# A change to a kernel

A Trainium2 kernel in raw Bass. Each change is traced through the code before it is run; then its result is given, and at the end why.

## The inputs

From the reference program:

~~~python
D_MODEL = 2048
BATCH = 1
SEQ = 512
DEPTH = 1
CHUNK = 64
HEAD_DIM = 128
SWA_Q_HEADS = 8
SWA_KV_HEADS = 2
SWA_GROUP = SWA_Q_HEADS // SWA_KV_HEADS
WINDOW = 128
WINDOW_CHUNKS = WINDOW // CHUNK
FOX_HEADS = 8
Q_BLOCK = 128
ROPE_THETA = 10000.0
D_FF = ((8 * D_MODEL // 3 + 255) // 256) * 256
EPS = 1e-6
NEG_INF = -1e30
SWA_Q_W = SWA_Q_HEADS * HEAD_DIM
SWA_KV_W = SWA_KV_HEADS * HEAD_DIM
FOX_W = FOX_HEADS * HEAD_DIM
IN_WIDTHS = (SWA_Q_W, SWA_KV_W, SWA_KV_W, FOX_W, FOX_W, FOX_W, FOX_HEADS, D_MODEL, D_MODEL)
IN_TOTAL = sum(IN_WIDTHS)
kernel_name = 'hybrid_swa_sink_fox_swiglu_adaln_block'
_drawn_inputs = setup_inputs
def setup_inputs(seed: int = 0) -> dict:
    key = jax.random.key(seed)
    ks = jax.random.split(key, 20)
    L, D = DEPTH, D_MODEL
    def nrm(k, shape, scale):
        return jax.random.normal(k, shape, jnp.float32) * scale
    return {
        'x': nrm(ks[0], (BATCH, SEQ, D), 1.0),
        'c': nrm(ks[1], (BATCH, D), 1.0),
        'w_ada': nrm(ks[2], (L, D, 6 * D), 0.5 * D ** -0.5),
        'b_ada': nrm(ks[3], (L, 6 * D), 0.01),
        'norm1_w': 1.0 + nrm(ks[4], (L, D), 0.02),
        'w_in': nrm(ks[5], (L, D, IN_TOTAL), D ** -0.5),
        'b_forget': 1.0 + nrm(ks[6], (L, FOX_HEADS), 0.5),
        'swa_q_norm_w': 1.0 + nrm(ks[7], (L, HEAD_DIM), 0.02),
        'swa_k_norm_w': 1.0 + nrm(ks[8], (L, HEAD_DIM), 0.02),
        'swa_sinks': nrm(ks[9], (L, SWA_Q_HEADS), 0.5),
        'fox_q_norm_w': 1.0 + nrm(ks[10], (L, HEAD_DIM), 0.02),
        'fox_k_norm_w': 1.0 + nrm(ks[11], (L, HEAD_DIM), 0.02),
        'w_o_swa': nrm(ks[12], (L, SWA_Q_W, D), SWA_Q_W ** -0.5),
        'w_o_fox': nrm(ks[13], (L, FOX_W, D), FOX_W ** -0.5),
        'w_out': nrm(ks[14], (L, D, D), D ** -0.5),
        'norm2_w': 1.0 + nrm(ks[15], (L, D), 0.02),
        'w_ffn_in': nrm(ks[16], (L, D, 2 * D_FF), D ** -0.5),
        'w_ffn_out': nrm(ks[17], (L, D_FF, D), D_FF ** -0.5),
    }
def setup_inputs(seed=0):
    import zlib
    import numpy as np
    out = dict(_drawn_inputs(seed))
    spreads = {}
    factors = {'b_ada': 5.848,
     'norm1_w': 8.0,
     'swa_q_norm_w': 8.0,
     'swa_k_norm_w': 8.0,
     'swa_sinks': 8.0,
     'fox_q_norm_w': 8.0,
     'fox_k_norm_w': 8.0,
     'norm2_w': 8.0}
    for name, (base, spread) in spreads.items():
        noise = np.random.default_rng([zlib.crc32(name.encode()), seed]).standard_normal(out[name].shape)
        drawn = base * np.exp(spread * noise) if base else spread * noise
        out[name] = __import__('jax').numpy.asarray(drawn.astype(out[name].dtype))
    for name, factor in factors.items():
        out[name] = (out[name] * factor).astype(out[name].dtype)
    return out
~~~

## The kernel

This version passes the check below. Parts that the changes do not touch are left out, as marked.

~~~python
from contextlib import ExitStack
import numpy as np
import concourse.bass as bass
from concourse import mybir
P = 128
ALU = mybir.AluOpType
ACT = mybir.ActivationFunctionType
F32 = mybir.dt.float32
F32R = mybir.dt.float32r
D = 2048
S = 512
TB = S // P
KD = D // P
# ... lines 14 to 30 left out
IN_TOTAL = G0 + 2 * D
UK = 4
UN = 2 * P
RING = 4
# ... lines 35 to 42 stand in the diff
A_R, A_N, A_I = F_R, 8, HQ
B_R, B_N, B_I = A_R + A_N * A_I, 8, HQ
B_LAST = 4
C_R, C_N, C_I = B_R + B_N * (B_I - 1) + B_LAST, 4, D // UN
D_R, D_N, D_I = C_R + C_N * C_I, 8, D // UN // 2
E_R = D_R + D_N * D_I
STEP = KD // UK
# ... lines 50 to 56 left out
HB = 2 * P
# ... lines 58 to 83 left out
assert sum(CHUNKS) == FG and CHUNKS[0] == CHUNKS[1] == PAIRS
# ... lines 85 to 103 left out
def build_block(nc, x, c, w_ada, b_ada, norm1_w, w_in, b_forget, swa_q_norm_w, swa_k_norm_w,
                swa_sinks, fox_q_norm_w, fox_k_norm_w, w_o_swa, w_o_fox, w_out, norm2_w,
                w_ffn_in, w_ffn_out, consts, out):
    with ExitStack() as ctx:
        def sem(name):
            return ctx.enter_context(nc.semaphore(name))
        T = 4 * S
        arena_base = (nc.sbuf_base + 31) // 32 * 32
        arena_bytes = nc.sbuf_usable_end - arena_base
        def at(name, offset, cols, dt=F32):
            assert offset + 4 * cols <= arena_bytes, (name, offset, cols)
            return nc.alloc_sbuf_tensor_at(name, [P, cols], dt, offset=arena_base + offset)
        H = 0
        STORE = H + 2 * KD * T
        RAW = STORE + 36 * T
# ... lines 119 to 121 left out
        ONES = SMALL + 2400
        FORGET = ONES + 4 * P
        TAB = FORGET + 2 * T
        WORK = TAB + 2 * T
# ... lines 126 to 131 left out
        x_rows = at("x_rows", STORE, TB * D)
        junk = at("junk", H, D)
        xn = at("xn", H + KD * T, KD * S)
        g_raw = [at("g_raw0", STORE + 17 * T, GK * GW), at("g_raw1", STORE + 14 * T, GK * GW)]
        g_hi = [at("g_hi0", STORE + 8 * T, GK * GW, F32R), at("g_hi1", STORE + 2 * T, GK * GW, F32R)]
        g_lo = [at("g_lo0", STORE + 11 * T, GK * GW, F32R), at("g_lo1", STORE + 5 * T, GK * GW, F32R)]
        g_first = [at("g_first_hi", H + 10 * T, GK * GW, F32R), at("g_first_lo", H + 13 * T, GK * GW, F32R)]
        x_raw = at("x_raw", STORE + 20 * T, KD * S)
        rot = at("rot", STORE, 10 * S)
        val = at("val", STORE + 10 * T, 10 * S)
        rot_r = at("rot_r", STORE, 10 * S, F32R)
        val_r = at("val_r", STORE + 10 * T, 10 * S, F32R)
        ones_r = at("ones_r", ONES, P, F32R)
        qf = at("qf", STORE + 20 * T, 8 * S)
        kf = at("kf", STORE + 28 * T, 8 * S)
        of_hi = at("of_hi", STORE + 20 * T, 8 * S, F32R)
        of_lo = at("of_lo", STORE + 28 * T, 8 * S, F32R)
        oa_hi = at("oa_hi", STORE + 2 * T, 8 * S, F32R)
        oa_lo = at("oa_lo", STORE + 12 * T, 8 * S, F32R)
        x2 = at("x2", STORE + 8 * T, KD * S)
        r2 = at("r2", STORE + 35 * T, S)
        mov = at("mov", H, PAIRS * 2 * CW, F32R)
        blocks_of = [at("blocks0", STORE + 24 * T, 8 * HB), at("blocks1", STORE + 28 * T, 8 * HB)]
        ht = at("ht", STORE + 32 * T, 2 * S)
        q12 = [at("q12_0", STORE + 34 * T, 2 * HB, F32R), at("q12_1", FORGET + 9 * T, 2 * HB, F32R)]
        u_stage = at("u_stage", STORE + 28 * T, 2 * CW, F32R)
        y_grp = [at("y_grp0", STORE + 28 * T, 4 * S), at("y_grp1", STORE + 32 * T, 4 * S)]
        out_st = at("out_st", H + 42 * T, 2 * TB * S)
        w_sum = [at("w_sum0", WHI + 14 * T, 4 * HB), at("w_sum1", FORGET + 7 * T, 4 * HB)]
        w_slot = [at("w_slot0", WHI, 2 * CW, F32R), at("w_slot1", WHI + 7 * T, 2 * CW, F32R),
                  at("w_slot2", FORGET, 2 * CW, F32R)]
        xr = at("xr", STORE + 24 * T, 4 * S)
        sq2 = at("sq2", STORE + 28 * T, 2 * S)
        sumsq = at("sumsq", STORE + 30 * T, S)
        small_all = at("small_all", SMALL, (ONES - SMALL) // 4)
        small, o = {}, 0
        for name, cols in (("ident", P), ("ones", P), ("mod", 6 * KD), ("bada", 6 * KD), ("vec", 52),
# ... lines 169 to 175 left out
        ident, ones, mod, bada, vec = (small[n] for n in ("ident", "ones", "mod", "bada", "vec"))
# ... lines 177 to 181 left out
        fq_rows = at("fq_rows", FORGET, S, F32R)
        fk_rows = at("fk_rows", FORGET + T, S, F32R)
        fq_set, fk_set = at("fq_set", FORGET, S), at("fk_set", FORGET + T, S)
        cos = at("cos", TAB, S)
        sin = at("sin", TAB + T, S)
        foxmask = at("foxmask", TAB, S)
# ... lines 188 to 194 stand in the diff
        full = at("full", W4, 4 * S)
        sq = at("sq", W4, 2 * S)
        sq_low = at("sq_low", W4, 2 * S, F32R)
# ... lines 198 to 203 left out
        BW = TAB + T + 8 * P
# ... lines 205 to 212 left out
        fz = at("fz", FORGET, 2 * S)
        bank = [ctx.enter_context(nc.psum_tensor(f"bank{b}", [P, S], F32)) for b in range(8)]
# ... lines 215 to 220 left out
        ada_mac, ada_summed, ada_cols = sem("ada_mac"), sem("ada_summed"), sem("ada_cols")
# ... lines 222 to 227 left out
        weights_ready = sem("weights_ready")
        g_landed = [sem("g_landed0"), sem("g_landed1")]
        x_squared, r_root, r_ready, diag_ready = (
# ... lines 231 to 236 stand in the diff
        tab_landed, vec_zeroed, y_rooted, x_rooted = sem("tab_landed"), sem("vec_zeroed"), sem("y_rooted"), sem("x_rooted")
        sink_set, sumsq_zero = sem("sink_set"), sem("sumsq_zero")
        f_act, f_dve = sem("f_act"), sem("f_dve")
# ... lines 240 to 244 left out
        y0_done, first_evicted, ramp_mod = sem("y0_done"), sem("first_evicted"), sem("ramp_mod")
# ... lines 246 to 290 left out
        after = {id(a): b for a, b in zip((ph_a, ph_b, ph_c), (ph_b, ph_c, ph_d))}
        def ahead(ph, i, j, last):
            j += LEAD
            n = B_LAST if last and ph is ph_b else ph["n"]
# ... lines 295 to 298 left out
            if ph is ph_d:
                return None
            return after[id(ph)], 0, j - n
        def numbers(ph, i, j):
            k = 2 if ph["ada"] is not None else 1
# ... lines 304 to 309 left out
        def sum_squares(dst, hi, low):
            nc.tensor.matmul(dst, lhsT=ones_r[:], rhs=hi, start=True, stop=False)
            return nc.tensor.matmul(dst, lhsT=ones_r[:], rhs=low, start=False, stop=True)
# ... lines 313 to 317 left out
        def y_rotate(eng, y):
# ... lines 319 to 329 left out
            dst = tile(rot, y) if isinstance(y, int) else rot[:, bass.ds((y - 1) * S + S, S)]
            eng.tensor_tensor(dst, hd, tmp, ALU.add).then_inc(y_chain, 1)
        def chunk(c):
            w = RG[c // STEP] * P
            slot = c % R_SLOTS * RING * UK * UN
            return ramp_w[:, slot:slot + 2 * UK * w].rearrange("p (b k n) -> p b k n", b=2, k=UK)
        def macs_to(c):
            p, j = divmod(c, STEP)
            return UK * STEP * RG0[p] + UK * (j + 1) * RG[p]
# ... lines 339 to 342 left out
        def raw_landed_at(v):
            return sum(16 if UNITS[n][0] == 2 else 32 for n in range(v % RING, v + 1, RING))
# ... lines 345 to 357 left out
            return w_sum[(v + 1) % 2]
        def ends(v):
            return UNITS[v][1] if 0 <= v < NV and UNITS[v][2] == UNITS[v][3] - 1 else None
        PLAIN_BANKS = (((0, 5), (1, 6)), ((4, 3), (2, 7)))
# ... lines 362 to 368 stand in the diff
        swa_blocks = [list(range(max(qb - 1, 0), qb + 1)) for qb in range(TB)]
        def starts(blocks):
            n, got = 0, []
            for b in blocks:
# ... lines 373 to 381 left out
        def _(sp):
# ... lines 383 to 385 left out
            def load(u, src, width=UN):
                dst = unit(w_raw, u).rearrange("p (k n) -> p k n", k=UK)
                sp.dma_start(dst[:, :, 0:width], src).then_inc(raw_landed[u % RING], 32)
            def load_pair(u, kq, col0, col1):
                dst = unit(w_raw, u).rearrange("p (k n) -> p k n", k=UK)
                for t, c0 in enumerate((col0, col1)):
                    sp.dma_start(dst[:, :, t * P:(t + 1) * P],
# ... lines 393 to 397 left out
            def summed(a):
                sp.wait_ge(ada_mac, UK * (a + 1))
            def load_first(p):
                k0 = p * GK
                dst = g_raw[p % 2][:].rearrange("p (k n) -> p k n", k=GK)
                for c0, a, b in ((KA0, 0, 4 * P), (G0 + D + (B_I - 1) * UN, 4 * P, GW)):
                    sp.dma_start(dst[:, :, a:b], w_in_k[:, k0:k0 + GK, c0:c0 + b - a]).then_inc(g_landed[p % 2], 16)
            def load_chunk(c):
                p, j = divmod(c, STEP)
                w = RG[p] * P
                for b, c0 in enumerate((D, 0)):
                    sp.dma_start(chunk(c)[:, b], w_ada_k[:, j * UK:(j + 1) * UK, c0 + RG0[p] * P:c0 + RG0[p] * P + w]
                                 ).then_inc(chunk_landed[c % R_SLOTS], 16)
            sp.wait_ge(vec_zeroed, 1)
            for v, r0 in ((c, 0), (norm1_w, KD), (norm2_w, 2 * KD)):
                sp.dma_start(vecrows[r0:r0 + KD, 0:P], v.rearrange("a (r p) -> (a r) p", p=P)).then_inc(vec_landed, 16)
            load_x(0)
# ... lines 415 to 421 stand in the diff
                load_chunk(n)
                if n in first_behind:
                    p = first_behind[n]
                    if p == 1:
                        sp.wait_ge(xn_ready, KD)
# ... lines 427 to 429 left out
            sp.wait_ge(ada_mac, macs_to(STEP * len(RG) - 2))
            with sp.Fori(0, A_I) as i:
                for j in range(A_N):
# ... lines 433 to 437 left out
                    summed(STEP * ADA_A + A_N * i + j - 2)
                    load_ada(A_U + 2 * j + 1, j % STEP, (2 * ADA_A + j // STEP * 2) * P + i * 2 * UN)
            summed(STEP * ADA_C - 1)
# ... lines 441 to 452 left out
            with sp.Fori(0, C_I) as i:
                for j in range(C_N):
# ... lines 455 to 457 left out
                    summed(STEP * ADA_C + C_N * i + j - 2)
                    load_ada(C_U + 2 * j + 1, j, 2 * ADA_C * P + i * UN)
            with sp.Fori(0, D_I) as i:
                for j in range(D_N):
                    split(D_R + D_N * i + j - 2)
                    load(D_U + 2 * j, w_out_k[:, (j % 4) * UK:(j % 4 + 1) * UK, bass.ds((j // 4) * UN + i * 2 * UN, UN)])
                    summed(STEP * ADA_D + D_N * i + j - 2)
                    load_ada(D_U + 2 * j + 1, j % STEP, (2 * ADA_D + j // STEP * 2) * P + i * 2 * UN)
            summed(STEP * (ADA_D + 2 * D_I) - 1)
            split(E_R - 1)
            for v, (part, g, s, steps, p, ch, n) in enumerate(UNITS):
# ... lines 469 to 472 left out
                dst = e_raw_slot(v).rearrange("p (k n) -> p k n", k=2)
                if part < 2:
                    for half, c0 in enumerate((DFF + g * HB, g * HB)):
                        sp.dma_start(dst[:, :, half * HB:(half + 1) * HB],
                                     w_fi_k[:, 2 * p:2 * p + 2, c0:c0 + HB]).then_inc(e_raw[v % RING], 16)
                else:
                    sp.dma_start(dst, w_fo_k[:, 2 * p:2 * p + 2, n * 2 * HB:(n + 1) * 2 * HB]
# ... lines 480 to 490 left out
        def _(pe):
            def gemm(r, slot, hi, lo, k0, banks, first, last, ready=None, reads=None, ks=range(UK)):
# ... lines 493 to 495 left out
                for k in ks:
                    if ready is not None:
                        pe.wait_ge(ready, reads(k0 + k))
                    for t, b in enumerate(banks):
                        cols = slice(k * UN + t * P, k * UN + (t + 1) * P)
                        first_k, last_k = first and k == 0, last and k == UK - 1
                        xh, xl = tile(hi, k0 + k), tile(lo, k0 + k)
                        nc.tensor.matmul(bank[b][:], lhsT=whi[:, cols], rhs=xh, start=first_k, stop=False)
                        nc.tensor.matmul(bank[b][:], lhsT=whi[:, cols], rhs=xl, start=False, stop=False)
                        mm = nc.tensor.matmul(bank[b][:], lhsT=wlo[:, cols], rhs=xh, start=False, stop=last_k)
                if ks[-1] == UK - 1:
                    mm.then_inc(unit_done, 1)
            def cols_of_step(s):
                pe.wait_ge(ada_summed, s + 3)
                pe.wait_ge(col_copied, s + 1)
                for t in range(2):
                    mm = nc.tensor.matmul(bank[4][:, t:t + 1], lhsT=ada_sum[:, t * P:(t + 1) * P],
                                          rhs=ones[:, 0:1], start=True, stop=True)
                mm.then_inc(ada_cols, 1)
# ... lines 515 to 519 left out
            for tb in range(TB):
                pe.wait_ge(x_landed[tb], 16)
                for q in range(4):
                    if tb:
                        pe.wait_ge(xt_copied if q < 2 else xt_dve, 2 * tb + q % 2 - 1)
                    for k in range(4 * q, 4 * q + 4):
                        mm = nc.tensor.transpose(bank[q][:, k % 4 * P:(k % 4 + 1) * P],
                                                 x_rows[:, tb * D + k * P:tb * D + (k + 1) * P], ident[:])
                    mm.then_inc(x_turned, 1)
            def normalised(k):
                if k >= len(NORM_BANKS):
                    pe.wait_ge(xn_copied, k - len(NORM_BANKS) + 1)
                for tb in range(TB):
                    mm = nc.tensor.matmul(bank[NORM_BANKS[k % len(NORM_BANKS)]][:, tb * P:(tb + 1) * P],
                                          lhsT=x_rows[:, tb * D + k * P:tb * D + (k + 1) * P],
                                          rhs=diag[:, tb * P:(tb + 1) * P], start=True, stop=True)
                mm.then_inc(xn_ready, 1)
# ... lines 537 to 551 stand in the diff
                    pe.wait_ge(lo_done, p + 1)
# ... lines 553 to 567 stand in the diff
                        mm.then_inc(y0_done, 1)
                if kk == GK - 1:
                    mm.then_inc(unit_done, 1)
            pe.wait_ge(xt_copied, 2 * TB)
            pe.wait_ge(xt_dve, 2 * TB)
            pe.wait_ge(vecs_copied, 2)
# ... lines 574 to 587 stand in the diff
                else:
                    pe.wait_ge(act_evicted, evicted)
                    pe.wait_ge(first_evicted, 2)
                pe.wait_ge(y_stats, y + 1)
                pe.wait_ge(y_sq_low, y + 1)
                sum_squares(bank[6][:], y_sq_hi(y), tile(sq_low, 0))
                for tb in range(TB):
                    mm = nc.tensor.transpose(bank[7][:, tb * P:(tb + 1) * P],
                                             sq[:, S + tb * P:S + (tb + 1) * P], ident[:])
                mm.then_inc(y_posts, 1)
            y_post(0, None)
            for i in range(A_I):
                for j in range(A_N):
# ... lines 601 to 613 left out
                    if j == (4 if i else 5):
# ... lines 615 to 618 left out
                        for t in range(2):
                            mm = sum_squares(bank[4 + t][:], x_sq_hi(i, t), tile(sq_low, t))
                        mm.then_inc(x_posts, 1)
# ... lines 622 to 624 left out
            def probabilities(where, n):
                pe.wait_ge(p_scaled, n)
                for b, (bk, cb) in enumerate(where):
                    mm = nc.tensor.transpose(bank[bk][:, cb * P:(cb + 1) * P], logits[:, b * P:(b + 1) * P], ident[:])
                mm.then_inc(p_turned, 1)
            def weighted_values(blocks, n):
# ... lines 631 to 634 left out
                for qb, b0 in enumerate(starts(blocks)):
                    for m, kb in enumerate(blocks[qb]):
                        mm = nc.tensor.matmul(bank[4][:, qb * P:(qb + 1) * P], lhsT=v_head[:, kb * P:(kb + 1) * P],
                                              rhs=pt[:, (b0 + m) * P:(b0 + m + 1) * P],
                                              start=m == 0, stop=m == len(blocks[qb]) - 1)
                mm.then_inc(pv_done, 1)
            for h in range(B_I):
                late = 1 if h == 0 else 0
                for j in range(B_N if h < B_I - 1 else B_LAST):
# ... lines 644 to 653 left out
                    if j == late:
# ... lines 655 to 659 left out
                        for qb in range(TB):
# ... lines 661 to 663 left out
                            mm = nc.tensor.matmul(bank[4 + qb][:, 0:n], lhsT=fq_head[:, qb * P:(qb + 1) * P],
                                                  rhs=fk_rows[:, 0:n], start=False, stop=True)
                        mm.then_inc(s_done, 1)
                    if j == 2 + late:
                        probabilities(fox_pt, 2 * h + 1)
                    if j == 3 + late:
                        weighted_values(fox_blocks, 2 * h + 1)
                        pe.wait_ge(q_copied, 2 * h + 2)
                        for qb in range(TB):
                            bk, c0 = swa_at[qb]
                            kb = swa_blocks[qb]
                            mm = nc.tensor.matmul(bank[bk][:, c0:c0 + len(kb) * P],
# ... lines 676 to 678 left out
                        mm.then_inc(s_done, 1)
# ... lines 680 to 718 left out
            for t in range(2):
                pe.wait_ge(x2_squared, KD - 1 + t)
                mm = nc.tensor.matmul(bank[4][:], lhsT=ones[:], rhs=tile(sq2, t), start=False, stop=t == 1)
            mm.then_inc(r2_sum, 1)
# ... lines 723 to 733 left out
            def plain_unit(v, g, s):
# ... lines 735 to 737 left out
                for k in range(2):
                    for part in range(2):
                        for t in range(2):
                            b = bank[PLAIN_BANKS[g][1 - part][t]]
                            cols = slice((2 * k + part) * HB + t * P, (2 * k + part) * HB + (t + 1) * P)
                            wh, wl = slot_hi(v)[:, cols], slot_lo(v)[:, cols]
                            if k == 0:
                                for n, (xh, xl) in enumerate(((q12h, q12l), (blk(mov_hi(s), 1), blk(mov_lo(s), 1)))):
                                    dst = b[:, (lo_tok, hi_tok)[n]]
# ... lines 747 to 752 left out
                            else:
# ... lines 754 to 758 left out
                                mm = nc.tensor.matmul(b[:], lhsT=wl, rhs=later[0], start=False, stop=last,
                                                      skip_group_check=True)
                mm.then_inc(e_unit, 1)
            def turn_block(g, tb, bk):
# ... lines 763 to 767 left out
                for q in range(4):
                    mm = nc.tensor.transpose(bank[bk][:, q * P:(q + 1) * P],
                                             y_grp[n % 2][:, q * S + tb * P:q * S + (tb + 1) * P], ident[:])
                mm.then_inc(o_turned, 1)
            pe.wait_ge(x2_done, KD + 4)
            pe.wait_ge(r2_root, 1)
            for v, (part, g, s, steps, p, ch, n) in enumerate(UNITS):
# ... lines 775 to 786 left out
                for idx, (bk, wb, qb) in enumerate(products):
                    if s == 0:
                        bank_free(idx, g)
                    xh, xl = blk(mov_hi(s), qb), blk(mov_lo(s), qb)
                    for t in range(2):
                        cols = slice(wb * HB + t * P, wb * HB + (t + 1) * P)
                        wh, wl = slot_hi(v)[:, cols], slot_lo(v)[:, cols]
                        dst = bank[bk][:, t * HB:(t + 1) * HB]
                        last = s == steps - 1
                        nc.tensor.matmul(dst, lhsT=wh, rhs=xh, start=s == 0 and t == 0, stop=False,
                                         skip_group_check=True)
                        nc.tensor.matmul(dst, lhsT=wh, rhs=xl, start=False, stop=False, skip_group_check=True)
                        mm = nc.tensor.matmul(dst, lhsT=wl, rhs=xh, start=False, stop=last, skip_group_check=True)
                    if last and idx < BLOCKS - 1:
                        mm.then_inc(prod_done, 1)
                mm.then_inc(e_unit, 1)
# ... lines 803 to 810 left out
        def _(act):
            def split(ph, i, j, last):
                at_ = ahead(ph, i, j, last)
                if at_ is None:
# ... lines 815 to 820 left out
                nc.scalar.activation(view[1], view[0], ACT.Copy).then_inc(hi_done, 1)
            def copy_cols(s):
                act.wait_ge(ada_cols, s + 2)
                act.wait_ge(mod_ready, s + 1)
                nc.scalar.activation(colraw[:], bank[4][:, 0:2], ACT.Copy).then_inc(col_copied, 1)
# ... lines 826 to 832 left out
            for tb in range(TB):
# ... lines 834 to 841 left out
                for q in range(2):
                    act.wait_ge(x_turned, 4 * tb + q + 1)
                    nc.scalar.activation(x_raw[:].rearrange("p (k n) -> p k n", k=KD)[:, 4 * q:4 * q + 4,
                                                                                     tb * P:(tb + 1) * P],
                                         bank[q][:].rearrange("p (k n) -> p k n", k=4), ACT.Copy
                                         ).then_inc(xt_copied, 1)
            def copy_norm(k):
                act.wait_ge(xn_ready, k + 1)
                nc.scalar.activation(tile(xn, k), bank[NORM_BANKS[k % len(NORM_BANKS)]][:], ACT.Copy).then_inc(xn_copied, 1)
            def first_high(p):
# ... lines 852 to 854 left out
                nc.scalar.activation(first_hi(p)[:], g_raw[p % 2][:], ACT.Copy).then_inc(hi_done, 1)
            def h_tile(n, k, t, src, a, b, whole):
                act.wait_ge(h_ready, n + 1)
                nc.scalar.activation(tile(whole, t), src, ACT.Identity, scale=a, bias=b).then_inc(h_full, 1)
                act.wait_ge(h_full, n + 1)
                nc.scalar.activation(tile(h_hi, k), tile(whole, t), ACT.Copy).then_inc(h_hi_done, 1)
# ... lines 861 to 863 left out
            nc.scalar.activation(fl_hi[:], fl_raw[:], ACT.Copy).then_inc(fl_hi_done, 1)
            first_high(0)
            for k in range(KD - 2, KD):
                copy_norm(k)
            for p, (k0, n_k) in enumerate(zip(RG0, RG)):
# ... lines 869 to 881 stand in the diff
                    for k in range(half, half + GK):
                        n = KD + k
                        a1_op = nc.scalar.activation(a1[:, k:k + 1], mod[:, n:n + 1], ACT.Identity,
                                                     scale=vec[:, n:n + 1], bias=vec[:, n:n + 1])
                    a1_op.then_inc(scale_ready, 1)
                    act.wait_ge(xn_copied, KD)
                    act.wait_ge(scale_ready, half // GK + 1)
                    if half == 10:
                        act.wait_ge(unit_done, 4)
                    for k in range(half, half + GK):
                        h_tile(k, k, k % 2, tile(xn, k), col(a1, k), col(mod, k), full)
            def y_evict(y, b, done=None):
# ... lines 894 to 896 left out
                nc.scalar.activation(tile(rot, y), bank[b][:], ACT.Identity, scale=wy[:, w:w + 1])
                nc.scalar.activation(tile(sq, 1), bank[b + 1][:], ACT.Copy).then_inc(done or act_evicted, 1)
            def y_roots(y):
                act.wait_ge(y_posts, y + 1)
                nc.scalar.activation(tile(rs, 0), bank[6][:], ACT.Sqrt, bias=eps[:], scale=1.0 / DH).then_inc(y_rooted, 1)
                nc.scalar.activation(tile(val, y), bank[7][:], ACT.Copy).then_inc(y_stats, 1)
# ... lines 903 to 905 left out
            act.wait_ge(ramp_mod, G_N)
# ... lines 907 to 913 left out
            act.wait_ge(unit_done, G_N - 1)
# ... lines 915 to 921 left out
            act.wait_ge(unit_done, G_N)
            act.wait_ge(ada_mac, UK * STEP * ADA0_STEPS)
# ... lines 924 to 933 left out
            nc.scalar.activation(fq_rows[:], fq_set[:], ACT.Copy)
            nc.scalar.activation(fk_rows[:], fk_set[:], ACT.Copy).then_inc(f_dve, 1)
            act.wait_ge(f_dve, 1)
            nc.scalar.activation(fz[0:HQ, S:2 * S], bank[5][0:HQ, :], ACT.Identity, bias=bf[0:HQ, :]
                                 ).then_inc(first_evicted, 1)
            act.wait_ge(gate_early, 16)
            def forget():
                for n, (f, b) in enumerate(((ACT.Exp, 0.0), (ACT.Ln, ones[0:HQ, 0:1]))):
# ... lines 942 to 994 left out
            def high_output(dst, n):
                act.wait_ge(pv_done, n + 2)
                nc.scalar.activation(dst, bank[4][:], ACT.Copy).then_inc(o_hi_done, 1)
            def swa_turned(h):
                act.wait_ge(p_turned, 2 * h + 2)
                nc.scalar.activation(pt[:, 4 * P:7 * P], bank[6][:, 0:3 * P], ACT.Copy).then_inc(pt_act, 1)
            def head_pair(h, last):
                for j in range(B_LAST if last else B_N):
# ... lines 1003 to 1005 left out
                    if j == 3:
                        act.wait_ge(p_turned, 2 * h + 1)
                        nc.scalar.activation(pt[:, 4 * P:7 * P], bank[5][:, 0:3 * P], ACT.Copy)
                        nc.scalar.activation(pt[:, 7 * P:10 * P], bank[6][:, 0:3 * P], ACT.Copy).then_inc(pt_act, 1)
# ... lines 1010 to 1027 left out
            def merge(i, last):
# ... lines 1029 to 1037 left out
                for t in range(2):
                    nc.scalar.activation(tile(h_hi, 2 * i + t), tile(gates, t), ACT.Copy).then_inc(m_hi_done, 1)
            merge(0, False)
            each(act, C_I, merge, 1)
            def high_p(v):
# ... lines 1043 to 1047 left out
                if v < V0:
                    nc.scalar.activation(blk(slot_hi(v), 0, 4), e_raw_slot(v), ACT.Copy).then_inc(hi_p, 1)
                else:
                    nc.scalar.activation(blk(slot_hi(v), 0, 3), blk(e_raw_slot(v), 1, 3), ACT.Copy).then_inc(hi_p, 1)
            def high_s(v):
                act.wait_ge(sums_done, 3 * (v - V0) + 3)
                nc.scalar.activation(blk(slot_hi(v), 3, 4), sums(v)[:], ACT.Copy).then_inc(hi_s, 1)
# ... lines 1055 to 1073 left out
            def h2_block(s):
                if s >= 2:
                    act.wait_ge(t_ready, s - 1)
                for t in range(2):
                    k = 2 * s + t
                    act.wait_ge(h2_scaled, k + 1)
                    dst = blocks_of[s % 2][:].rearrange("p (b n) -> p b n", n=HB)[:, t:4:2, :]
# ... lines 1081 to 1083 left out
            def h2_high(s):
# ... lines 1085 to 1091 left out
                nc.scalar.activation(blk(mov_hi(s), 0, 3), blk(b, 1, 3), ACT.Copy).then_inc(h2_hi, 1)
            def h2_high_t(s):
                act.wait_ge(h2_comb, 3 * s + 3)
                nc.scalar.activation(blk(mov_hi(s), 3, 4), blk(blocks_of[s % 2], 4, 4), ACT.Copy).then_inc(h2_hi_t, 1)
# ... lines 1096 to 1104 left out
            def evict(g):
# ... lines 1106 to 1110 left out
                nc.scalar.activation(blk(b0, 4, 2), bank[0][:], ACT.Copy).then_inc(ev_act, 1)
                act.wait_ge(prod_done, 6 * (g - PG) + 5)
                nc.scalar.activation(blk(b0, 0, 2), bank[4][:], ACT.Copy).then_inc(ev_act, 1)
# ... lines 1114 to 1117 left out
            def u_high(g):
# ... lines 1119 to 1123 left out
                nc.scalar.activation(u_stage[:, 0:CW], blk(b0, 1, 7), ACT.Copy).then_inc(u_hi_done, 1)
            def copy_out(m, bk):
# ... lines 1126 to 1129 left out
                nc.scalar.activation(tile(out_st, (n % 2) * TB + tb), bank[bk][:], ACT.Copy).then_inc(o_copied, 1)
# ... lines 1131 to 1148 left out
            for w in range(V0, NV):
# ... lines 1150 to 1152 left out
                if ends(w) is not None:
                    evict(ends(w))
                g = ends(w - 1)
                if g is not None and PG <= g < FG:
                    silu(g)
                g = ends(w - 3)
                if g is not None and 0 < g < FG:
# ... lines 1160 to 1169 left out
        def _(dve):
            v = nc.vector
            def split(ph, i, j, last):
                at_ = ahead(ph, i, j, last)
                if at_ is None:
# ... lines 1175 to 1181 left out
                if p["ada"] is not None:
                    acc = ada_acc if p is ph_a else ada_acc2
                    mac(p["ada"] + p["n"] // STEP * ii + jj // STEP, jj % STEP, p["u"] + 2 * jj + 1,
                        ii * (2 * p["n"] // RING), acc, jj // STEP % 2, p is not ph_a)
            def mac(s, kq, u, uses, accs, s_set, strict):
                dve.wait_ge(raw_landed[u % RING], (u // RING + uses) * 32 + 32)
                w = unit(w_raw, u)
                for k in range(UK):
                    acc = accs[:, (2 * s_set + k % 2) * UN:(2 * s_set + k % 2 + 1) * UN]
                    wk, ck = w[:, k * UN:(k + 1) * UN], cact[:, kq * UK + k:kq * UK + k + 1]
                    if kq == 0 and k < 2:
                        if k == 0:
                            dve.wait_ge(ada_summed, s + (2 if strict else 1))
                        v.tensor_scalar(acc, wk, ck, None, ALU.mult).then_inc(ada_mac, 1)
                    else:
                        dve.wait_ge(ada_mac, s * STEP * UK + kq * UK + k - 1)
                        v.scalar_tensor_tensor(out=acc, in0=wk, scalar=ck, in1=acc, op0=ALU.mult,
                                               op1=ALU.add).then_inc(ada_mac, 1)
            v.memset(vecrows[:], 0.0).then_inc(vec_zeroed, 1)
            v.memset(eps[:], EPS)
            v.memset(ones[:], 1.0).then_inc(ones_set, 1)
            dve.wait_ge(ones_set, 1)
            v.tensor_copy(ones_r[:], ones[:])
# ... lines 1205 to 1219 left out
            def ramp_mac(p, m):
                c, k = STEP * p + m // UK, m % UK
                if k == 0:
                    dve.wait_ge(chunk_landed[c % R_SLOTS], 32 * (c // R_SLOTS + 1))
# ... lines 1224 to 1231 stand in the diff
                    v.scalar_tensor_tensor(out=acc, in0=wk, scalar=ck, in1=acc, op0=ALU.mult,
                                           op1=ALU.add).then_inc(ada_mac, RG[p])
            def first_low(p):
# ... lines 1235 to 1245 left out
                for tb in range(TB):
                    v.tensor_scalar(diag[:, tb * P:(tb + 1) * P], ident[:], rr[:, tb:tb + 1], None,
                                    ALU.mult).then_inc(diag_ready, 1)
# ... lines 1249 to 1256 stand in the diff
                        diagonals()
                    ramp_mac(p, m)
                    if (p, m) == (1, 0):
                        forget_low()
                    if (p, m) in h_behind:
# ... lines 1262 to 1267 stand in the diff
            def y_low(y):
                dve.wait_ge(y_squared, y + 1)
                v.tensor_tensor(tile(sq_low, 0), tile(sq, 0), y_sq_hi(y).bitcast(F32), ALU.subtract
# ... lines 1271 to 1286 left out
            def forget():
# ... lines 1288 to 1291 left out
                v.tensor_tensor_scan(f0, z, z, 0.0, ALU.add, ALU.min).then_inc(f_dve, 1)
# ... lines 1293 to 1331 left out
            def masked(blocks, where, mask, n, stats, h=None):
                dve.wait_ge(masks_landed, 32)
                if h is not None:
# ... lines 1335 to 1337 left out
                for qb, b0 in enumerate(starts(blocks)):
# ... lines 1339 to 1341 left out
                    v.tensor_tensor_reduce(out=logits[:, b0 * P:b0 * P + w], in0=bank[bk][:, c0:c0 + w],
                                           in1=mask[:, wide - w:wide], scale=1.0, scalar=-3.0e38, op0=ALU.add,
# ... lines 1344 to 1349 left out
            def normalise(blocks, n, h=None):
                dve.wait_ge(p_done, n)
                if h is not None:
                    v.tensor_tensor(rowsum[:], rowsum[:], esink[:], ALU.add).then_inc(sums_added, 1)
# ... lines 1354 to 1360 left out
            def low_output(dst, hi, n):
                dve.wait_ge(o_hi_done, n)
                v.tensor_tensor(dst, bank[4][:], hi.bitcast(F32), ALU.subtract).then_inc(o_ready, 1)
# ... lines 1364 to 1395 left out
            def merge(i, last):
# ... lines 1397 to 1413 left out
                for t in range(2):
                    v.tensor_tensor(tile(gates, t), tile(gates, t), tile(gates, 2 + t), ALU.add).then_inc(m_step, 1)
# ... lines 1416 to 1421 left out
            def residual(i, q):
# ... lines 1423 to 1425 left out
                for t in range(2):
                    v.scalar_tensor_tensor(out=tile(x2, 2 * d + t), in0=bank[(2, 0)[q] + t][:],
                                           scalar=col(mod, 2 * KD + 2 * d + t), in1=tile(xr, 2 * q + t),
                                           op0=ALU.mult, op1=ALU.add).then_inc(x2_done, 1)
# ... lines 1430 to 1507 left out
            def plain_product(g):
                for t in range(2):
                    dve.wait_ge(sg_done, 2 * g + t + 1)
                    dst = b0[:].rearrange("p (b n) -> p b n", n=HB)[:, t:4:2, :]
# ... lines 1512 to 1514 left out
            def evict(g, w, tail=False):
# ... lines 1516 to 1520 left out
                v.tensor_tensor(c11, bank[1][:], c11, ALU.add).then_inc(ev_dve, 1)
# ... lines 1522 to 1525 left out
                v.tensor_tensor(c21, bank[6][:], c12, ALU.add).then_inc(ev_dve, 1)
                dve.wait_ge(ev_act, 2 * (g - PG) + 2)
                v.tensor_tensor(c12, c12, d, ALU.add).then_inc(ev_dve, 1)
                dve.wait_ge(ev_dve, 7 * (g - PG) + 3)
                v.tensor_tensor(d, c21, d, ALU.add).then_inc(ev_dve, 1)
# ... lines 1531 to 1533 left out
                v.tensor_tensor(c21, bank[3][:], c21, ALU.add).then_inc(ev_dve, 1)
# ... lines 1535 to 1541 left out
            def u_product(g):
                dve.wait_ge(ev_dve, 7 * (g - PG) + 6)
                for t in range(2):
                    dve.wait_ge(sg_done, 2 * g + t + 1)
                    dst = blk(b0, 2 - 2 * t, 2)
                    v.tensor_tensor(dst, blk(b0, 4 + 2 * t, 2), dst, ALU.mult).then_inc(u_mul, 1)
# ... lines 1548 to 1551 left out
            def accumulate(g, blocks):
# ... lines 1553 to 1555 left out
                for b in blocks:
# ... lines 1557 to 1560 left out
                    v.scalar_tensor_tensor(out=y, in0=blk(b0, b), scalar=mod[:, m:m + 1], in1=y,
                                           op0=ALU.mult, op1=ALU.add).then_inc(y_acc, 1)
# ... lines 1563 to 1624 left out
        def _(pool):
# ... lines 1626 to 1637 left out
            def add_halves(s, accs, s_set):
                pool.wait_ge(ada_mac, s * (STEP * UK) + STEP * UK)
                pool.wait_ge(ada_cols, s + 1)
                even, odd = (accs[:, (2 * s_set + n) * UN:(2 * s_set + n + 1) * UN] for n in range(2))
                g.tensor_tensor(ada_sum[:], even, odd, ALU.add).then_inc(ada_summed, 1)
            def add_bias(s, ct):
                pool.wait_ge(col_copied, s + 2)
                g.tensor_tensor(col(mod, ct, 2), colraw[:], col(bada, ct, 2), ALU.add).then_inc(mod_ready, 1)
# ... lines 1646 to 1698 left out
            def add_squares(d):
                for t in range(2):
                    pool.wait_ge(x2_squared, 2 * d + t + 1)
                    pool.wait_ge(x2_summed, 2 * d + t + 2)
                    g.tensor_tensor(sumsq[:], sumsq[:], tile(sq2, t), ALU.add).then_inc(x2_summed, 1)
# ... lines 1704 to 1783 left out
~~~

## The check

Each version is built for the chip and then run in the instruction-level simulator with its race detector on. The run must end, and the outputs must be finite and agree with the reference within bounds. A version can fail by a data race, a semaphore race, a deadlock, NaN or inf, wrong values, a read of memory that it has not written, or a refusal by the build. The simulator fills memory that was never written with NaN and refuses most reads of bytes that still belong to an earlier tile.

## Change 1, to the kernel above

~~~diff
--- before.py
+++ after.py
@@ -35,8 +35,8 @@
 LEAD = 3
 GK = 2
 G_N = KD // GK
-RG = (2,) * G_N
-RG0 = tuple(range(0, KD, 2))
+RG = (2, 4, 4, 2, 2, 2)
+RG0 = (0, 2, 6, 10, 12, 14)
 R_SLOTS = 3
 GW = 6 * P
 F_R = G_N
@@ -188,7 +188,11 @@
         swamask = at("swamask", TAB + T, 2 * P)
         ada_acc = at("ada_acc", WORK, 4 * UN)
         ramp_acc = [(at("ramp_even0", TAB, S), at("ramp_odd0", TAB + T, S)),
-                    (at("ramp_even1", FORGET, S), at("ramp_odd1", FORGET + T, S))] * (G_N // 2)
+                    (at("ramp_even1", FORGET, 2 * S), at("ramp_odd1", WORK, 2 * S)),
+                    (at("ramp_even2", TAB, 2 * S), at("ramp_odd2", STORE, 2 * S)),
+                    (at("ramp_even3", WORK, S), at("ramp_odd3", WORK + T, S)),
+                    (at("ramp_even4", FORGET, S), at("ramp_odd4", FORGET + T, S)),
+                    (at("ramp_even5", TAB, S), at("ramp_odd5", TAB + T, S))]
         ada_acc2 = at("ada_acc2", FORGET, 4 * UN)
         ada_sum = at("ada_sum", WORK + 16 * UN, UN)
         W4 = WORK + 20 * UN
@@ -231,6 +235,7 @@
             sem("x_squared"), sem("r_root"), sem("r_ready"), sem("diag_ready"))
         x_turned, xt_copied, xt_dve, x_spilled, xn_ready, xn_copied = (
             sem("x_turned"), sem("xt_copied"), sem("xt_dve"), sem("x_spilled"), sem("xn_ready"), sem("xn_copied"))
+        ramp_summed, cols_out = sem("ramp_summed"), sem("cols_out")
         gate_done, gate_out, gate_early = sem("gate_done"), sem("gate_out"), sem("gate_early")
         h_full, h_hi_done, h_ready = sem("h_full"), sem("h_hi_done"), sem("h_ready")
         act_evicted = sem("act_evicted")
@@ -362,7 +367,8 @@
         FIRST_SLOT = {1: 0, 2: 1, 4: 0, 5: 1, 6: 0, 7: 1}
         FIRST_AFTER = {3: 0, 4: 1, 5: 2, 6: 4, 7: 5}
         NORM_BANKS = (0, 1, 2, 3, 5, 6, 7)
-        COLS_BEHIND = {2 * p - 2: p for p in range(1, G_N)}
+        COLS_AMONG = {1: 1, 5: 2, 7: 3, 11: 4, 13: 5}
+        FILL = {0: 8, 1: 22, 2: 4, 5: 8, 6: 3, 14: 5}
         TAIL = (2, 3, 0, 1)
         OUT_BLOCK = ((0, 0), (1, 0), (0, HB), (1, HB), (2, HB), (3, HB), (2, 0), (3, 0))
         fox_blocks = [list(range(qb + 1)) for qb in range(TB)]
@@ -415,7 +421,7 @@
             load_x(1)
             load_x(2)
             load_x(3)
-            first_behind = {2: 0, 8: 1, 10: 2, 13: 3, 17: 4, 21: 5, 25: 6, 29: 7}
+            first_behind = {2: 0, 7: 1, 8: 2, 10: 3, 12: 4, 14: 5, 17: 6, 20: 7}
             for n in range(STEP * len(RG)):
                 if n >= R_SLOTS:
                     sp.wait_ge(ada_mac, macs_to(n - R_SLOTS))
@@ -537,15 +543,15 @@
             def fill(b, times):
                 for n in range(times):
                     nc.tensor.matmul(bank[b][:, 2 * P:4 * P], lhsT=ones[:], rhs=small_all[:, 0:2 * P], start=True, stop=True)
-            def ramp_cols(p):
+            def begin_cols(p):
                 if p:
-                    pe.wait_ge(ramp_mod, RG0[p] // GK)
-                pe.wait_ge(ada_mac, macs_to(STEP * p + STEP - 1))
-                for t in range(2 * RG[p]):
-                    for n in range(2):
-                        mm = nc.tensor.matmul(bank[4][:, t:t + 1], lhsT=ramp_acc[p][n][:, t * P:(t + 1) * P],
-                                              rhs=ones[:, 0:1], start=n == 0, stop=n == 1)
-                mm.then_inc(ada_cols, RG[p])
+                    pe.wait_ge(cols_out, p)
+                pe.wait_ge(ramp_summed, p + 1)
+            def ramp_col(p, t):
+                mm = nc.tensor.matmul(bank[4][:, t:t + 1], lhsT=ramp_acc[p][0][:, t * P:(t + 1) * P],
+                                      rhs=ones[:, 0:1], start=True, stop=True)
+                if t == 2 * RG[p] - 1:
+                    mm.then_inc(ada_cols, RG[p])
             def first_unit(k):
                 p, kk = divmod(k, GK)
                 if kk == 0:
@@ -553,15 +559,21 @@
                 pe.wait_ge(h_ready, k + 3)
                 whi, wlo = first_hi(p), first_lo(p)
                 xh, xl = tile(h_hi, k), tile(h_lo, k)
+                among, columns = COLS_AMONG.get(k), 0
                 for t, b in ((4, 2), (5, 3), (0, 6), (2, 7), (None, 5), (1, 0), (3, 1)):
                     if t is None:
                         wh, wl, dst = fl_hi[:, k * HQ:(k + 1) * HQ], fl_lo[:, k * HQ:(k + 1) * HQ], bank[b][0:HQ, :]
                     else:
                         cols = slice(kk * GW + t * P, kk * GW + (t + 1) * P)
                         wh, wl, dst = whi[:, cols], wlo[:, cols], bank[b][:]
-                    nc.tensor.matmul(dst, lhsT=wh, rhs=xh, start=k == 0, stop=False)
-                    nc.tensor.matmul(dst, lhsT=wh, rhs=xl, start=False, stop=False)
-                    mm = nc.tensor.matmul(dst, lhsT=wl, rhs=xh, start=False, stop=k == KD - 1)
+                    for w, x in ((wh, xh), (wh, xl), (wl, xh)):
+                        mm = nc.tensor.matmul(dst, lhsT=w, rhs=x, start=k == 0 and w is wh and x is xh,
+                                              stop=k == KD - 1 and w is wl)
+                        if among is not None and columns < 2 * RG[among]:
+                            if columns == 0:
+                                begin_cols(among)
+                            ramp_col(among, columns)
+                            columns += 1
                     if k == KD - 1 and t == 5:
                         mm.then_inc(gate_done, 1)
                     if k == KD - 1 and t == 2:
@@ -574,14 +586,17 @@
             pe.wait_ge(diag_ready, TB)
             for k in range(KD):
                 normalised(k)
-            ramp_cols(0)
+            begin_cols(0)
+            for t in range(2 * RG[0]):
+                fill(4, 1)
+                ramp_col(0, t)
             pe.wait_ge(xn_copied, KD)
-            fill(7, 8)
             pe.wait_ge(fl_ready, 1)
             for k in range(KD):
+                if k in FILL:
+                    pe.wait_ge(cols_out, 1 + sum(behind < k for behind in COLS_AMONG))
+                    fill(4, FILL[k])
                 first_unit(k)
-                if k in COLS_BEHIND:
-                    ramp_cols(COLS_BEHIND[k])
             def y_post(y, evicted):
                 if isinstance(y, int) and y == 0:
                     pe.wait_ge(first_evicted, 1)
@@ -869,13 +884,15 @@
                 if p:
                     first_high(k0 // GK)
                 act.wait_ge(ada_cols, 1 + k0 + n_k)
+                nc.scalar.activation(ada_sum[:, 0:2 * n_k], bank[4][:, 0:2 * n_k], ACT.Copy).then_inc(cols_out, 1)
+                act.wait_ge(cols_out, p + 1)
                 for half in range(k0, k0 + n_k, GK):
                     if half > k0:
                         first_high(half // GK)
                     for r0, c0 in ((KD, 0), (0, n_k)):
                         for k in range(half, half + GK):
                             n, c = r0 + k, c0 + k - k0
-                            mod_op = nc.scalar.activation(mod[:, n:n + 1], bank[4][:, c:c + 1], ACT.Identity,
+                            mod_op = nc.scalar.activation(mod[:, n:n + 1], ada_sum[:, c:c + 1], ACT.Identity,
                                                           bias=bada[:, n:n + 1])
                     mod_op.then_inc(ramp_mod, 1)
                     act.wait_ge(ramp_mod, half // GK + 1)
@@ -1224,8 +1241,10 @@
                 wk, ck = chunk(c)[:, :, k, :], cact[:, m:m + 1]
                 acc = ramp_acc[p][m % 2][:].rearrange("p (b n) -> p b n", b=2)
                 if m < 2:
+                    if p == 2:
+                        dve.wait_ge(xn_ready, KD)
                     if p >= 2:
-                        dve.wait_ge(ramp_mod, RG0[p - 1] // GK)
+                        dve.wait_ge(ramp_mod, (1, 3, 3, 5)[p - 2])
                     v.tensor_scalar(acc, wk, ck, None, ALU.mult).then_inc(ada_mac, RG[p])
                 else:
                     dve.wait_ge(ada_mac, UK * STEP * RG0[p] + RG[p] * (m - 1))
@@ -1249,8 +1268,9 @@
             def forget_low():
                 dve.wait_ge(fl_hi_done, 1)
                 v.tensor_tensor(fl_lo[:], fl_raw[:], fl_hi[:].bitcast(F32), ALU.subtract).then_inc(fl_ready, 1)
-            h_behind = {(k // 2 + 1, 8 + 2 * (k % 2)): k for k in range(KD - 2)}
-            w_behind = {(1, 1): 0} | {(p, 12): p for p in range(1, G_N)}
+            h_behind = {(1, 7): 0, (1, 8): 1, (2, 5): 2, (2, 6): 3, (2, 8): 4, (2, 9): 5, (3, 10): 6, (3, 12): 7,
+                        (3, 14): 8, (3, 15): 9, (4, 10): 10, (4, 12): 11, (5, 11): 12, (5, 13): 13}
+            w_behind = {(1, 1): 0, (1, 12): 1, (2, 7): 2, (2, 12): 3, (3, 13): 4, (4, 2): 5, (4, 14): 6, (5, 14): 7}
             for p in range(len(RG)):
                 for m in range(UK * STEP):
                     if (p, m) == (0, 0):
@@ -1262,6 +1282,8 @@
                         h_low(h_behind[p, m])
                     if (p, m) in w_behind:
                         first_low(w_behind[p, m])
+                dve.wait_ge(ada_mac, macs_to(STEP * p + STEP - 1))
+                v.tensor_tensor(ramp_acc[p][0][:], ramp_acc[p][0][:], ramp_acc[p][1][:], ALU.add).then_inc(ramp_summed, 1)
             for k in range(RG0[-1], KD):
                 h_low(k)
             dve.wait_ge(ramp_mod, G_N)
~~~

### Trace

1. Hunks in order.
- `RG`/`RG0`: six groups of 2,4,4,2,2,2 tiles.
- `ramp_acc`: six buffer pairs over TAB, FORGET, WORK and STORE.
- Semaphores `ramp_summed` and `cols_out` are new.
- `COLS_AMONG` and `FILL` replace `COLS_BEHIND`.
- `first_behind` moves the SP loads of first weights.
- PE: `begin_cols`/`ramp_col` on bank 4, woven into `first_unit`; fills move from bank 7 to bank 4.
- ACT copies bank 4 into `ada_sum` and reads mod from there.
- DVE: new waits at `m < 2`, new `h_behind`/`w_behind`, and a halves sum after each group.

2. Sizes. T = 2048 bytes = S columns. A group accumulates 2·RG·128 columns: 512 for RG=2, 1024 for RG=4. Pairs 1 and 2 are declared `2 * S`, the others `S`. `ramp_odd1` fills WORK to WORK+4096; `ada_sum` starts at WORK+16*UN = WORK+4096, so they touch without overlap. `full` and `sq` start 1024 bytes later. A chunk holds 2·UK·w = 4096 columns for w=512; the slot stride RING·UK·UN is also 4096. The declaration of `ramp_w` is left out.

3. Counts. `ada_mac` gains RG[p] for each of 16 macs: 32, 96, 160, 192, 224, 256. `macs_to(STEP*p+3)` gives 16·RG0[p]+16·RG[p], the same numbers. The mac wait `16*RG0[p] + RG[p]*(m-1)` covers mac m-2, whose accumulator is reused. The ramp adds 2+4+4+2+2+2 = 16 to `ada_cols`; ACT waits for 3, 7, 11, 13, 15, 17, so one earlier increment comes from an unprinted line, as the old form also needed.

4. Accumulator reuse. `ramp_mod` values: group 0 gives 1, group 1 gives 2 and 3, group 2 gives 4 and 5, then 6, 7, 8.
- Group 2 reuses TAB after 1: group 0 was read by PE and copied.
- Group 3 takes WORK after 3 and group 4 takes FORGET after 3: group 1 is finished.
- Group 5 takes TAB after 5: group 2 is finished.
- `ramp_odd2` at STORE lies over `x_rows`; `dve.wait_ge(xn_ready, KD)` puts it after PE's last `normalised`. The `g_hi1` block begins at STORE+2T, just past it. `rot` tiles 0 and 1 are written by ACT after `ramp_mod` G_N.

5. Could the halves sum read unfinished macs? `dve.wait_ge(ada_mac, macs_to(STEP * p + STEP - 1))` covers all sixteen, and PE reads the result after `ramp_summed` p+1. Each `ramp_col` is now one matmul with start and stop.

6. Does filling bank 4 spoil the columns or collide? A fill with start=True clears the has_written bits of the whole bank, not its data (PSUM page of the Trainium skill), and every column matmul overwrites. For the ACT read, PE and ACT must not meet in one bank and quadrant. At k=0 and k=1 the wait is `cols_out` 1; k=2 and k=5 wait 2; k=6 waits 3; k=14 waits 6. Each equals the number of groups issued so far. `begin_cols(p)` waits `cols_out` p. Every ACT read is finished before PE writes again. In `begin_cols(0)` ACT has no read pending, since it waits for `ada_cols` 3.

7. Interleaving in `first_unit`. There are 21 main matmuls and at most 8 columns. `mm` inside `ramp_col` is local, so `then_inc` stays on the main matmul. `unit_done` is attached to the last one, after all columns. start is true only for k=0 with (wh, xh); stop only with wl at k=15. The main banks are 2,3,6,7,5,0,1, never 4.

8. Column order. Accumulator blocks are b=0 (offset D) and b=1 (offset 0), each RG tiles. ACT pairs `(KD, 0), (0, n_k)` with `c = c0 + k - k0`. For group 1, half 4: c = 2,3 and 6,7 of eight. The copy writes exactly `2 * n_k` columns and `cols_out` p+1 is waited before reading, so nothing unwritten is read.

9. `ada_sum` against Pool: `add_halves(16)` needs `ada_mac` 272, which needs DVE macs after `dve.wait_ge(ramp_mod, G_N)`. ACT's last mod read came before that increment. Ordered.

10. Deadlock, first trips. DVE sums group 0; PE columns; ACT `cols_out` 1, h 0 and 1. DVE (1,0) gives `fl_ready`, (1,1) low 0, (1,7) and (1,8) h 0 and 1. (1,12) low 1 needs ACT high 1, fed by the load behind chunk 7, which waits for `macs_to(4)` and `xn_ready`; both are available. `ramp_summed` 2 follows. PE k=1 needs `h_ready` 4, then 2; it gives `ada_cols` 7.

11. Middle. DVE (2,5) h 2 needs ACT after `ada_cols` 7: met. (2,7) low 2 needs high 2 after h 3: met at (2,6). (2,12) low 3 needs high 3 after unit 0: PE k=1 done. PE k=5 needs h 5 from (2,9), then `ramp_summed` 3. (3,10) h 6 follows. (3,13) low 4 needs high 4 after unit 1: done. PE k=7 needs h 7, then `ramp_summed` 4, after (3,15) h 9; ACT reaches h 9 without k=7. ACT at half 10 waits `unit_done` 4, which k=7 gives.

12. Last trips. (4,2) low 5: high 5 stands before ACT's wait for 13. (4,10) h 10 follows k=7. (4,14) low 6 needs unit 4 (k=8,9), whose inputs are h 9 and low 4. k=11 takes `ramp_summed` 5. (5,11) h 12 follows; (5,14) low 7 needs unit 5, finished at k=11. k=13 takes 6, ACT reaches 17, `h_low` 14 and 15 close. `h_behind` covers 0..13, `w_behind` covers 0..7 in order. No cycle appears.

13. Loads. Chunk n waits for n-3, which shares its slot. First weights 4 behind chunk 12, 5 behind 14, 6 behind 17 and 7 behind 20 come after lows 2, 3, 4 and 5 at reachable points; the exact SP wait is left out. The final wait is now `macs_to(22)`: chunk 21 (slot 0) and 22 (slot 1) are free, only slot 2 may be live; formerly chunk 31 in slot 1 was. If `w_raw` shares slot 0 this holds, but the placement is left out.

14. Remaining unknowns. The last group now ends in TAB rather than FORGET, so `cos`/`sin` loads must wait for `ramp_mod` 8; those loads are unprinted. Group 1 writes WORK with no new wait; the places of `diag` and `vecrows` are unprinted.

15. Weighing: every printed dependence closes. The riskiest new access is `ramp_odd2` over `x_rows`, closed by `dve.wait_ge(xn_ready, KD)`. A race over TAB or WORK stays possible only through unseen lines. The forecast is a pass.

Verdict before the run: it passes the check (chance of passing: 75 in 100).

### Result

The version passed the check. It also gave the right result on a Trainium2 chip.

## Why change 1 passed

A near version failed with a data race:

~~~text
PsumBankConflict: PSUM bank conflict (core 0): Activation READ(bank4) and the earlier PE WRITE(bank4) both use PSUM bank 4, partitions 0-31, and nothing orders them: the earlier instruction is PE instruction #221 and engine Activation is only synchronized with PE instructions through #205.
Prior Instruction I-1994 :  PE Matmult out=[dt.float32@bank4_set+256:[[512, 128], [1, 256]]] in=[dt.float32@small_all_98_set:[[600, 128], [1, 256]], dt.float32@small_all_98_set+128:[[600, 128], [1, 128]]] start_tensor_calc=True stop_tensor_calc=True tile_size=(128, 128) tile_position=(0, 0) 
[cut]
~~~

From that version to this one (the hunks that bear on the fault; one other is left out):

~~~diff
--- before.py
+++ after.py
@@ -236,5 +236,5 @@
         x_turned, xt_copied, xt_dve, x_spilled, xn_ready, xn_copied = (
             sem("x_turned"), sem("xt_copied"), sem("xt_dve"), sem("x_spilled"), sem("xn_ready"), sem("xn_copied"))
-        ramp_summed = sem("ramp_summed")
+        ramp_summed, cols_out = sem("ramp_summed"), sem("cols_out")
         gate_done, gate_out, gate_early = sem("gate_done"), sem("gate_out"), sem("gate_early")
         h_full, h_hi_done, h_ready = sem("h_full"), sem("h_hi_done"), sem("h_ready")
@@ -546,5 +546,5 @@
             def begin_cols(p):
                 if p:
-                    pe.wait_ge(ramp_mod, RG0[p] // GK)
+                    pe.wait_ge(cols_out, p)
                 pe.wait_ge(ramp_summed, p + 1)
             def ramp_col(p, t):
@@ -594,5 +594,7 @@
             pe.wait_ge(fl_ready, 1)
             for k in range(KD):
-                fill(7 if k == 0 else 4, FILL.get(k, 0))
+                if k in FILL:
+                    pe.wait_ge(cols_out, 1 + sum(behind < k for behind in COLS_AMONG))
+                    fill(4, FILL[k])
                 first_unit(k)
             def y_post(y, evicted):
@@ -883,4 +885,6 @@
                     first_high(k0 // GK)
                 act.wait_ge(ada_cols, 1 + k0 + n_k)
+                nc.scalar.activation(ada_sum[:, 0:2 * n_k], bank[4][:, 0:2 * n_k], ACT.Copy).then_inc(cols_out, 1)
+                act.wait_ge(cols_out, p + 1)
                 for half in range(k0, k0 + n_k, GK):
                     if half > k0:
@@ -889,5 +893,5 @@
                         for k in range(half, half + GK):
                             n, c = r0 + k, c0 + k - k0
-                            mod_op = nc.scalar.activation(mod[:, n:n + 1], bank[4][:, c:c + 1], ACT.Identity,
+                            mod_op = nc.scalar.activation(mod[:, n:n + 1], ada_sum[:, c:c + 1], ACT.Identity,
                                                           bias=bada[:, n:n + 1])
                     mod_op.then_inc(ramp_mod, 1)
~~~

The place most likely to break is PSUM bank 4. PE fills it with dummy matmuls to stay busy, while ACT still has to read the column sums from the same bank. The PSUM page supplies the rule: two engines must not access one bank and quadrant together, even at other addresses. The message enforces it: the fill wrote `bank4_set+256`, and ACT read the low columns.

The near version ran `fill(7 if k == 0 else 4, FILL.get(k, 0))` with no wait, while ACT read `bank[4][:, c:c + 1]` in many small activations. ACT was synchronized only through PE #205, and the fill was #221. Likely this is the fill at k=2: if #205 is the eighth column of group 1, 13 main matmuls follow and #221 is the third fill. The near version's `FILL` values are not printed.

Now ACT copies the columns once into `ada_sum` with `.then_inc(cols_out, 1)`. PE does `pe.wait_ge(cols_out, 1 + sum(behind < k for behind in COLS_AMONG))` before each fill of the loop over `k` (the single fills among the group 0 columns come before the `ada_cols` increment that ACT's first copy waits for), and `pe.wait_ge(cols_out, p)` before the next columns. The increment sits on the reading instruction, so it marks that read's completion. The opposite direction is ordered by `act.wait_ge(ada_cols, 1 + k0 + n_k)`.

The trace in hindsight. The forecast was right. Step 6 decided it: it recounted the fill waits as 1, 1, 2, 2, 3 and 6 at k = 0, 1, 2, 5, 6 and 14, each the number of column groups issued by then. Step 15 ranked `ramp_odd2` over `x_rows` as the riskiest access, whereas the near run points to bank 4.
Steps 10 to 13 leaned partly on left-out waits in `first_high`, `first_low` and the SP loads. Step 14 left open the `cos`/`sin` loads into TAB and the placement of `diag` and `vecrows`. The pass under the race detector settles these for the simulator; the chip run shows a right result, not the absence of every race.

To carry over. When filler matmuls are moved into a PSUM bank that another engine reads, check at each filler trip that PE waits for a semaphore incremented by the last such read issued for that bank, whatever columns the filler writes.
